# A change to a kernel

A Trainium2 kernel in raw Bass. Each change is traced through the code before it is run; then its result is given, and at the end why.

## The inputs

From the reference program:

~~~python
D_MODEL = 1024
BATCH = 1
SEQ = 256
DEPTH = 2
CHUNK = 64
HEAD_DIM = 64
ATTN_WIDTH = D_MODEL // 2
RWKV_WIDTH = D_MODEL - ATTN_WIDTH
N_Q_HEADS = ATTN_WIDTH // HEAD_DIM
N_KV_HEADS = 2
GQA_GROUP = N_Q_HEADS // N_KV_HEADS
KV_WIDTH = N_KV_HEADS * HEAD_DIM
WINDOW = 128
WINDOW_CHUNKS = WINDOW // CHUNK
N_RWKV_HEADS = RWKV_WIDTH // HEAD_DIM
DECAY_LORA = max(32, int(round(1.8 * D_MODEL ** 0.5 / 32)) * 32)
AAA_LORA = max(32, int(round(1.8 * D_MODEL ** 0.5 / 32)) * 32)
GATE_LORA = max(32, int(round(0.6 * D_MODEL ** 0.8 / 32)) * 32)
RWKV_LNX_EPS = 64e-5
PEER_HEADS = 8
PEER_TOPK = 16
N_SUBKEYS = 128
N_EXPERTS = N_SUBKEYS * N_SUBKEYS
PEER_HALF = 128
PEER_TOKEN_BLOCK = 128
PLE_DIM = 256
NORM_EPS = 1e-6
NEG_INF = -1e30
OFF_Q = 0
OFF_K = OFF_Q + ATTN_WIDTH
OFF_V = OFF_K + KV_WIDTH
OFF_RWKV = OFF_V + KV_WIDTH
RWKV_IN = 3 * RWKV_WIDTH + DECAY_LORA + AAA_LORA + GATE_LORA
IN_WIDTH = OFF_RWKV + RWKV_IN
kernel_name = "hybrid_swa_rwkv7_peer_block"
~~~

The reference program's inputs, by name, type and shape:

~~~text
x: float32 [1, 256, 1024]
p: float32 [2, 1, 256, 256]
norm_mix: float32 [2, 1024]
w_in: float32 [2, 1024, 2592]
b_in: float32 [2, 2592]
attn_sinks: float32 [2, 8]
attn_out_norm: float32 [2, 512]
rwkv_mu: float32 [2, 1824]
rwkv_w0: float32 [2, 512]
rwkv_w_up: float32 [2, 64, 512]
rwkv_a0: float32 [2, 512]
rwkv_a_up: float32 [2, 64, 512]
rwkv_g_up: float32 [2, 160, 512]
rwkv_k_k: float32 [2, 512]
rwkv_k_a: float32 [2, 512]
rwkv_r_k: float32 [2, 8, 64]
rwkv_lnx_w: float32 [2, 512]
rwkv_lnx_b: float32 [2, 512]
w_out: float32 [2, 1024, 1024]
norm_ffn: float32 [2, 1024]
peer_wq: float32 [2, 1024, 2048]
peer_keys: float32 [2, 2, 128, 128]
peer_u: float32 [2, 16384, 1024]
peer_v: float32 [2, 16384, 1024]
norm_ple: float32 [2, 1024]
ple_proj: float32 [2, 256, 1024]
ple_gate: float32 [2, 1024, 1024]
norm_final: float32 [1024]
~~~

## The kernel

This version passes the check below. Parts that the changes do not touch are left out, as marked.

~~~python
from contextlib import ExitStack
import numpy as np
import concourse.bass as bass
from concourse import mybir
F32 = mybir.dt.float32
F32R = mybir.dt.float32r
F16 = mybir.dt.float16
U32 = mybir.dt.uint32
ALU = mybir.AluOpType
ACT = mybir.ActivationFunctionType
AX = mybir.AxisListType
P = 128
DEPTH, SEQ, D = 2, 256, 1024
TB = SEQ // P
KT = D // P
CHUNK, HD, NH, NKV = 64, 64, 8, 2
# ... lines 17 to 50 left out
K_ID, K_ONES, K_PMASK, K_LMASK, K_EYE, K_RESET, K_DIST0, K_DIST1, K_IOTA, K_IOTA16 = 0, 128, 256, 384, 768, 832, 1088, 1216, 1472, 1600
NCONST = 1616
LEVELS = 6
# ... lines 54 to 59 left out
def half(c):
    return slice(64 * c, 64 * c + 64)
# ... lines 62 to 66 left out
PROD_BANKS = (0, 1, 2, 3, 4, 5, 6, 7)
SCAN_ORDER = (0, 1, 2, 3, 5, 4, 7, 6)
B_SA, B_Y, B_RHS, B_ST = 0, 2, 4, 6
def two_groups(g):
    order = []
    for i in range(4):
        order += [(4 * g + i, 0), (4 * g + 4 + i, 1)]
    for i in range(4):
        order += [(4 * g + i, 1), (4 * g + 4 + i, 0)]
    return order
class Tile:
    def __init__(self, layer, slab, half, count, low, by_pool):
        self.layer, self.slab, self.half, self.count, self.low, self.by_pool = layer, slab, half, count, low, by_pool
# ... lines 80 to 85 left out
def hybrid_encoder(nc, x, w_slabs, peer_slabs, vecs, consts, p_t, g_final, out):
    with ExitStack() as ctx:
        def sem(name):
            return ctx.enter_context(nc.semaphore(name))
        first = (nc.sbuf_base + 31) // 32 * 8
        def place(name, at, shape, dt=F32):
            return nc.alloc_sbuf_tensor_at(name, [P] + shape, dt, offset=4 * (first + at))
# ... lines 93 to 96 left out
        cst = place("cst", 14336, [NCONST])
# ... lines 98 to 102 left out
        M = 19424
        high = place("high", M, [DEEP, D], F32R)
        low = place("low", M + DEEP * D, [DEEP, D], F32R)
        R = M + 8192
# ... lines 107 to 114 left out
        prods = place("prods", R + 1808, [TB * NH, 4, CHUNK])
        sw = place("sw", M - 16, [4, SEQ])
        csum = place("csum", M + 1008, [4, SEQ])
        wedge = place("wedge", M + 2032, [4, NCHUNK, CHUNK + 1])
        winv = place("winv", R + 20480, [4, SEQ])
        kk = place("kk", M + 5120, [4, SEQ])
        sqk = place("sqk", M + 6144, [4, SEQ])
# ... lines 122 to 130 stand in the diff
        sa = place("sa", R + 1536, [4, HD])
        yc = place("yc", R + 6144, [TB, 512])
        ysq = place("ysq", R + 7168, [TB, 512])
        ytmp = place("ytmp", R + 8192, [4, SEQ])
        lg0 = place("lg0", R + 10240, [NH, P])
        lg1 = place("lg1", R + 11264, [NH, 2 * P])
        PT0 = place("PT0", R + 13312, [NH, P])
        PT1 = place("PT1", R + 14336, [NH, 2, P])
        ar = place("ar", R + 11264, [4, TB, 2, P])
        bt = place("bt", R + 13312, [4, SEQ])
# ... lines 141 to 177 left out
        PS = ctx.enter_context(nc.psum_tensor("PS", [P, 8, 512], F32))
        ident = cst[:, K_ID:K_ID + P]
        ones2 = cst[:, K_ONES:K_ONES + P]
        iota = cst[:, K_IOTA:K_IOTA + NSUB]
        iota16 = cst[:, K_IOTA16:K_IOTA16 + TOPK]
        nil = zeros[:].bitcast(F16)[:, 0:P]
        nil512 = nil.unsqueeze(1).broadcast_to([P, 4, P])
# ... lines 185 to 194 left out
        in_x0, in_x1, in_c, in_c2, in_v, in_p, in_g, p_hi, p_lo = (sem(n) for n in ("in_x0", "in_x1", "in_c", "in_c2", "in_v", "in_p", "in_g", "p_hi", "p_lo"))
        filled = [sem(f"filled{i}") for i in range(RING)]
        part_hi, low_dve, low_pool, part_used = (sem(n) for n in ("part_hi", "low_dve", "low_pool", "part_used"))
        zeros_made = sem("zeros_made")
        sumsq, rms, xn_ready, xT_ps, hT_hi, hT_lo = (sem(n) for n in ("sumsq", "rms", "xn_ready", "xT_ps", "hT_hi", "hT_lo"))
        x_ready, out_ps, gate_ps = (sem(n) for n in ("x_ready", "out_ps", "gate_ps"))
        bq_ready, in_evac, mixed = (sem(n) for n in ("bq_ready", "in_evac", "mixed"))
        vtA_ps, vtA_ready, sc_ps, lg_made, nm_ready, p_ready = (sem(n) for n in ("vtA_ps", "vtA_ready", "sc_ps", "lg_made", "nm_ready", "p_ready"))
        pT_ps, pT_ready, pv_ps, ao_ready, ao_ssq, ao_ms, ao_rms, ao_normed, aoT_ps, yTa_hi, yTa_ready = (
            sem(n) for n in ("pT_ps", "pT_ready", "pv_ps", "ao_ready", "ao_ssq", "ao_ms", "ao_rms", "ao_normed", "aoT_ps", "yTa_hi", "yTa_ready"))
        lora_in, lora_ps, gates_ready, g_ready = (sem(n) for n in ("lora_in", "lora_ps", "gates_ready", "g_ready"))
        kk_ready = sem("kk_ready")
        sqk_ready, kss_ps, kss_max, knorm, rn_ps, csum_ready, decay_ready = (
# ... lines 208 to 215 stand in the diff
            sem(n) for n in ("yc_ready", "ysq_ready", "yv_ready", "ystd", "yn_ready", "yT_ps", "yg_ready", "yTr_hi", "yTr_ready"))
        q_ready, psc_ps, psc_ready = (sem(n) for n in ("q_ready", "psc_ps", "psc_ready"))
        bd_ready, bexp_ready, slot_ready, slot_ps, slot_T = (sem(n) for n in ("bd_ready", "bexp_ready", "slot_ready", "slot_ps", "slot_T"))
        parts_made, repeated = sem("parts_made"), sem("repeated")
        is_i2_made, hots_made, spread_ps, gates_summed, gated = (sem(n) for n in ("is_i2_made", "hots_made", "spread_ps", "gates_summed", "gated"))
        ga_ready, w_hi, w_lo, peer_ps = (sem(n) for n in ("ga_ready", "w_hi", "w_lo", "peer_ps"))
        sgm_ready, ple_sum = (sem(n) for n in ("sgm_ready", "ple_sum"))
        out_ready, out_done = sem("out_ready"), sem("out_done")
        dve_step, act_step, pool_step = sem("dve_step"), sem("act_step"), sem("pool_step")
# ... lines 225 to 232 left out
        def _(sp):
            for tb in range(TB):
                sp.dma_start(xres[:, tb], x[:, tb]).then_inc((in_x0, in_x1)[tb], 16)
            sp.dma_start(cst[:, 0:K_PMASK], consts[:, 0:K_PMASK]).then_inc(in_c, 16)
# ... lines 237 to 255 left out
            for L in range(DEPTH):
                for n in range(S_PEER + RING):
# ... lines 258 to 261 left out
                    if L == 0 and n == 1:
                        sp.dma_start(cst[:, K_PMASK:], consts[:, K_PMASK:]).then_inc(in_c2, 16)
# ... lines 264 to 269 left out
                with sp.Fori(0, DVE_U // (2 * RING)) as i:
# ... lines 271 to 273 left out
                with sp.Fori(0, (S_VV - S_UV) // RING) as i:
# ... lines 275 to 277 left out
                with sp.Fori(0, (S_PLE - S_VV) // RING - 1) as i:
# ... lines 279 to 291 left out
        def _(pool):
# ... lines 293 to 295 left out
            steps = [1]
            def link(ins):
                steps[0] += 1
                ins.then_inc(pool_step, 1)
                pool.wait_ge(pool_step, steps[0])
            def norm(r):
                for tb in range(TB):
                    pool.wait_ge(sumsq, TB * r + tb + 1)
                    link(pool.tensor_scalar(rstd[:, tb:tb + 1], ssq[:, tb:tb + 1], EPS, None, ALU.add))
                    pool.tensor_tensor(rstd[:, tb:tb + 1], rstd[:, tb:tb + 1], minus_half, ALU.pow).then_inc(rms, 1)
            for L in range(DEPTH):
                norm(3 * L)
                pool.wait_ge(ao_ms, L + 1)
                pool.tensor_tensor(arstd, assq, minus_half.broadcast_to([P, TB]), ALU.pow).then_inc(ao_rms, 1)
                pool.wait_ge(kss_max, L + 1)
# ... lines 311 to 327 stand in the diff
                    pool.wait_ge(part_hi, tile.count + 1)
                    b = tile.count % DEEP
                    pool.tensor_tensor(low[:, b], raw(tile.slab, tile.half), high[:, b].bitcast(F32), ALU.subtract).then_inc(low_pool, 1)
                def split_tile(half, place, count, j):
                    pool.wait_ge(part_hi, count + 1)
                    b = (c0[L] + j) % DEEP
                    pool.tensor_tensor(low[:, b], ring[:, place, half * D:(half + 1) * D], high[:, b].bitcast(F32), ALU.subtract).then_inc(low_pool, 1)
                with pool.Fori(0, POOL_U // 8) as i:
# ... lines 336 to 340 left out
        def _(act):
            steps = [0]
            def link(ins):
                steps[0] += 1
                ins.then_inc(act_step, 1)
                act.wait_ge(act_step, steps[0])
            def split(tile):
# ... lines 348 to 350 left out
                act.copy(high[:, tile.count % DEEP], raw(tile.slab, tile.half)).then_inc(part_hi, 1)
# ... lines 352 to 365 left out
            for L in range(DEPTH):
# ... lines 367 to 377 left out
                if L == 0:
                    act.wait_ge(in_p, 16)
                    act.copy(pTh[:], praw[:]).then_inc(p_hi, 1)
                def exps(tb):
# ... lines 382 to 386 left out
                    act.activation(asink[:, tb * NH:(tb + 1) * NH], asink[:, tb * NH:(tb + 1) * NH], ACT.Exp).then_inc(p_ready, 1)
                def evacuate_pT(n):
                    act.wait_ge(pT_ps, 6 * L + n + 1)
                    src = PS[:, PT_BANKS[n]]
                    if n < 2:
                        act.copy(PT0[:, 4 * n:4 * n + 4], src.rearrange("p (a b) -> p a b", a=4)).then_inc(pT_ready, 1)
                    else:
                        act.copy(PT1[:, 2 * (n - 2):2 * (n - 1)], src.rearrange("p (a c b) -> p a c b", a=2, c=2)).then_inc(pT_ready, 1)
                for m in range(IN_TILES):
# ... lines 396 to 407 left out
                    if m == 8:
                        act.wait_ge(vtA_ps, L + 1)
                        act.copy(vtA[:], PS[:, 0, 0:TB * P]).then_inc(vtA_ready, 1)
# ... lines 411 to 442 left out
                act.copy(gT[:], PS[:, 2:4].rearrange("p a (b c) -> p (a b) c", b=2)).then_inc(g_ready, 1)
                ends = wedge[:, :, :, CHUNK].rearrange("p t c -> p c t")
                act.wait_ge(decay_ready, 2 * L + 1)
                act.copy(wend[0:64], ends[0:64])
                act.copy(wend[64:128, :, 0:2], ends[64:128, :, 2:4])
                act.copy(wend[64:128, :, 2:4], ends[64:128, :, 0:2]).then_inc(wend_ready, 1)
                def token_order(n):
                    act.wait_ge(tok_ps, 2 * (3 * L + n + 1))
                    act.copy((vtok, btok, ktok)[n][:], PS[:, TOK_BANKS[n]:TOK_BANKS[n] + 2]).then_inc(tok_ready, 1)
                token_order(0)
                act.wait_ge(bonus_ps, L + 1)
# ... lines 454 to 469 stand in the diff
                quarter = lambda v, c: v[:, c // 2, (c % 2) * 256:(c % 2 + 1) * 256]
                def square(c):
                    act.wait_ge(yc_ready, NCHUNK * L + c + 1)
                    act.activation(quarter(ysq, c), quarter(yc, c), ACT.Square, scale=HD ** -0.5).then_inc(ysq_ready, 1)
                def root(c):
                    act.wait_ge(yv_ready, NCHUNK * L + c + 1)
                    act.activation(gvar[:, 4 * c:4 * c + 4], gvar[:, 4 * c:4 * c + 4], ACT.Sqrt).then_inc(ystd, 1)
                for c in range(NCHUNK):
                    act.wait_ge(sa_ps, 2 * (NCHUNK * L + c + 1))
                    act.copy(sa[:].rearrange("p (a b) d -> p a (b d)", a=2), PS[:, B_SA:B_SA + 2, 0:128]).then_inc(sa_ready, 1)
# ... lines 480 to 484 left out
                    act.copy(quarter(ytok, c).rearrange("p (a b) -> p a b", a=2), PS[:, B_Y:B_Y + 2, 0:128]).then_inc(y_ready, 1)
# ... lines 486 to 488 left out
                for n in range(2):
                    split(projection_tile(L, "out", 4 + n))
                    act.wait_ge(yg_ready, 2 * L + n + 1)
                    act.copy(hTh[:, 4 + 2 * n:6 + 2 * n], ytmp[:, 2 * n:2 * n + 2]).then_inc(yTr_hi, 1)
# ... lines 493 to 501 left out
                def split_tile(count, j, place, half, fill):
                    act.wait_ge(part_used, c0[L] + count - DEEP + 1)
                    act.wait_ge(filled[place], fill)
                    act.copy(high[:, (c0[L] + j) % DEEP], ring[:, place, half * D:(half + 1) * D]).then_inc(part_hi, 1)
                def split_u(i, j):
                    split_tile(8 * i + j, j, j // 2 % RING, j % 2, 16 * fills(L, S_PEER + j // 2) + 16 * i)
                def scores_out(m):
                    act.wait_ge(psc_ps, HC * L + m + 1)
                    act.copy(sc[:, :, m], PS[:, m % 4, 0:SEQ].rearrange("p (a b) -> p a b", a=TB)).then_inc(psc_ready, 1)
                for m in range(HC):
                    tile = projection_tile(L, "wq", m)
                    act.wait_ge(part_used, tile.count + 1)
                    act.copy(qT[:, m], PS[:, 4 + m % 4, 0:SEQ]).then_inc(q_ready, 1)
# ... lines 515 to 527 left out
                def split_w(s, place, j, v_before):
                    act.wait_ge(part_used, c0[L] + 1 + v_before)
                    act.copy(WH[:, j % 2:j % 2 + 1], GA[:, bass.ds(place, 1)]).then_inc(w_hi, 1)
                g0 = NGROUPS * NQ * L
                def repeat(g, group, b):
# ... lines 533 to 535 left out
                    act.copy(repeats[:, b], decoded[:, :, tokens].unsqueeze(3).broadcast_to([P, 4, GROUP, REP])).then_inc(repeated, 1)
# ... lines 537 to 624 left out
        def _(dve):
            steps = [0]
            def link(ins):
                steps[0] += 1
                ins.then_inc(dve_step, 1)
                dve.wait_ge(dve_step, steps[0])
            def split(tile):
                dve.wait_ge(part_hi, tile.count + 1)
                b = tile.count % DEEP
                dve.tensor_tensor(low[:, b], raw(tile.slab, tile.half), high[:, b].bitcast(F32), ALU.subtract).then_inc(low_dve, 1)
            def norm(r, gain, meanwhile=None):
                for tb in range(TB):
                    dve.wait_ge(rms, TB * r + tb + 1)
                    dve.tensor_scalar(xn[:, tb], xres[:, tb], rstd[:, tb:tb + 1], None, ALU.mult).then_inc(xn_ready, 1)
# ... lines 639 to 641 left out
            def transposed_lows(r, gain):
                for k in range(KT):
                    dve.wait_ge(hT_hi, KT * r + k // 2 * 2 + 2)
                    dve.scalar_tensor_tensor(hTl[:, k], PS[:, k // 2, (k % 2) * SEQ:(k % 2 + 1) * SEQ], gain[:, k:k + 1],
                                             hTh[:, k].bitcast(F32), ALU.mult, ALU.subtract).then_inc(hT_lo, 1)
            def bc(col, n):
                return col.unsqueeze(2).broadcast_to([P, col.shape[1], n])
            for L in range(DEPTH):
# ... lines 650 to 659 left out
                if L == 0:
                    dve.wait_ge(p_hi, 1)
                    dve.tensor_tensor(pTl[:], praw[:], pTh[:].bitcast(F32), ALU.subtract).then_inc(p_lo, 1)
                    dve.wait_ge(in_c2, 16)
                    dve.tensor_copy(iota_half[:], iota)
                dve.tensor_scalar(bq8, V[:, C_BIN:C_BIN + T_K], HD ** -0.5, None, ALU.mult).then_inc(bq_ready, 1)
                dve.memset(fpad[:, :, 0:1], 0.0).then_inc(dve_step, 1)
                steps[0] += 1
                dve.wait_ge(dve_step, steps[0])
# ... lines 669 to 683 left out
                for m in range(IN_TILES):
# ... lines 685 to 707 left out
                    elif m == 16:
                        for tb in range(TB):
# ... lines 710 to 714 left out
                            dve.tensor_tensor(ao[:, tb].rearrange("p (h d) -> p h d", h=NH),
                                              PS[:, 1 + tb].rearrange("p (h d) -> p h d", h=NH),
                                              bc(aden[:, c], HD), ALU.mult).then_inc(ao_ready, 1)
                    elif m == 18:
                        dve.wait_ge(ao_ssq, TB * (L + 1))
                        dve.tensor_scalar(assq, assq, 1.0 / 512, EPS, ALU.mult, ALU.add).then_inc(ao_ms, 1)
                        dve.wait_ge(ao_rms, L + 1)
                        for tb in range(TB):
                            ins = dve.tensor_scalar(ao[:, tb], ao[:, tb], arstd[:, tb:tb + 1], None, ALU.mult)
                        ins.then_inc(ao_normed, 1)
                for t in range(4):
                    ins = dve.tensor_scalar(kk[:, t], fm[:, 4 + t], V[:, C_KK + t:C_KK + t + 1], None, ALU.mult)
                link(ins)
                dve.tensor_tensor(sqk[:], kk[:], kk[:], ALU.mult).then_inc(sqk_ready, 1)
                dve.memset(wedge[:, :, :, 0:1], 1.0)
                for k in range(4):
                    dve.wait_ge(yTa_hi, 4 * L + k // 2 * 2 + 2)
                    ins = dve.scalar_tensor_tensor(hTl[:, k], PS[:, AOT_BANKS[k // 2], (k % 2) * SEQ:(k % 2 + 1) * SEQ], V[:, C_AN + k:C_AN + k + 1],
                                                   hTh[:, k].bitcast(F32), ALU.mult, ALU.subtract)
                ins.then_inc(yTa_ready, 1)
                dve.wait_ge(kss_ps, L + 1)
                dve.tensor_scalar(knrm, PS[:, 6, 0:TB * NH], 1e-24, None, ALU.max).then_inc(kss_max, 1)
                dve.wait_ge(gates_ready, 2 * L + 1)
                for t in range(4):
                    ins = dve.tensor_tensor_scan(csum[:, t], cst[:, K_RESET:K_RESET + SEQ], sw[:, t], 0.0, ALU.mult, ALU.add)
                ins.then_inc(csum_ready, 1)
                dve.wait_ge(gates_ready, 2 * L + 2)
                for t in range(4):
                    ins = dve.tensor_scalar(kmod[:, t], avec[:, t], 1.0, V[:, C_KA + t:C_KA + t + 1], ALU.subtract, ALU.mult)
                link(ins)
                link(dve.scalar_tensor_tensor(kmod[:], kmod[:], 1.0, fm[:, 4:8], ALU.add, ALU.mult))
                for t in range(4):
                    ins = dve.scalar_tensor_tensor(rkprod[:, t], fm[:, t], V[:, C_RK + t:C_RK + t + 1], kmod[:, t], ALU.mult, ALU.mult)
                ins.then_inc(rk_ready, 1)
                dve.wait_ge(rn_ps, L + 1)
                link(dve.tensor_tensor(kk[:], kk[:], PS[:, 6:8].rearrange("p a (b c) -> p (a b) c", b=2), ALU.mult))
                dve.tensor_tensor(bvec[:], kk[:], avec[:], ALU.mult).then_inc(dve_step, 1)
                steps[0] += 1
                bvec_made = steps[0]
                halves = lambda t: t[:].rearrange("p a (b c s) -> p (a b) c s", b=TB, c=2)
                edges = wedge[:].rearrange("p t (b c) s -> p (t b) c s", b=TB)
                arv = ar[:].rearrange("p a b q (c s) -> p (a b) q c s", c=2)
                dve.wait_ge(decay_ready, 2 * L + 1)
                dve.scalar_tensor_tensor(arv[:, :, 0], halves(kk), -1.0, edges[:, :, :, 0:CHUNK], ALU.mult, ALU.mult)
                dve.wait_ge(dve_step, bvec_made)
                dve.wait_ge(decay_ready, 2 * (L + 1))
                dve.tensor_tensor(bt[:], bvec[:], winv[:], ALU.mult).then_inc(bkt_ready, 1)
# ... lines 762 to 767 stand in the diff
                    dve.wait_ge(prod_ps, 8 * L + n + 1)
                    s, q = 8 * (n // 2 % 2) + n % 2, n // 4
# ... lines 770 to 800 stand in the diff
                    if part == 0:
                        dve.wait_ge(y_ready, NCHUNK * L + c + 1)
                        link(dve.tensor_reduce(gmean[:, cs], y4, AX.X, ALU.add))
                        link(dve.tensor_scalar(gmean[:, cs], gmean[:, cs], -1.0 / HD, None, ALU.mult))
                        dve.tensor_tensor(yc4, y4, bc(gmean[:, cs], HD), ALU.add).then_inc(yc_ready, 1)
                    elif part == 1:
                        dve.wait_ge(ysq_ready, NCHUNK * L + c + 1)
                        link(dve.tensor_reduce(gvar[:, cs], ysq4, AX.X, ALU.add))
                        dve.tensor_scalar(gvar[:, cs], gvar[:, cs], LNX_EPS, None, ALU.add).then_inc(yv_ready, 1)
                    else:
                        dve.wait_ge(ystd, NCHUNK * L + c + 1)
                        link(dve.reciprocal(gvar[:, cs], gvar[:, cs]))
                        dve.tensor_tensor(yc4, yc4, bc(gvar[:, cs], HD), ALU.mult).then_inc(yn_ready, 1)
                dve.wait_ge(wend_ready, L + 1)
                for c in range(NCHUNK):
                    dve.wait_ge(rhs_ps, 2 * (NCHUNK * L + c + 1))
                    dve.tensor_copy(rhs[:].rearrange("p (a b) d -> p a (b d)", a=2), PS[:, B_RHS:B_RHS + 2, 0:128]).then_inc(rhs_ready, 1)
                    if c == 0:
                        split(projection_tile(L, "out", LEVELS - 3))
# ... lines 820 to 829 left out
                    decay = wend[:, c].rearrange("p (a b) -> p a b", a=2).unsqueeze(3).broadcast_to([P, 2, 2, HD])
                    if c:
                        link(dve.tensor_tensor(state, pairs(ST[:, (c - 1) % 2]), gain, ALU.add))
                        dve.tensor_tensor(state, state, decay, ALU.mult).then_inc(st_ready, 1)
                    else:
                        dve.tensor_tensor(state, gain, decay, ALU.mult).then_inc(st_ready, 1)
# ... lines 836 to 844 left out
                for n in range(2):
# ... lines 846 to 852 left out
                    dve.tensor_tensor(ytmp[:, ts], ytmp[:, ts], gT[:, ts], ALU.mult).then_inc(yg_ready, 1)
# ... lines 854 to 875 left out
                def split_tile(count, j, place, half):
                    dve.wait_ge(part_hi, c0[L] + 1 + count)
                    b = (c0[L] + j) % DEEP
                    dve.tensor_tensor(low[:, b], ring[:, place, half * D:(half + 1) * D], high[:, b].bitcast(F32), ALU.subtract).then_inc(low_dve, 1)
# ... lines 880 to 898 left out
                for tb in range(TB):
# ... lines 900 to 907 left out
                    dve.tensor_tensor(s3, bestv[:], bestv[:, :, 0:1].broadcast_to([P, PH, TOPK]), ALU.subtract).then_inc(bd_ready, 1)
# ... lines 909 to 921 left out
                dve.tensor_tensor(s3, s3, bc(gsum, TOPK), ALU.mult).then_inc(slot_ready, 1)
# ... lines 923 to 926 left out
                def one_hots(g, b, chunk):
# ... lines 928 to 932 left out
                    dve.tensor_tensor(is_i2[:, b, :, 0:width].rearrange("p t (a c) -> p t a c", c=REP),
                                      iotas[:, start // REP:(start + width) // REP].unsqueeze(1).broadcast_to([P, GROUP, width // REP, REP]),
                                      repeats[:, b, 1].unsqueeze(2).broadcast_to([P, GROUP, width // REP, REP]), ALU.is_equal).then_inc(is_i2_made, 1)
# ... lines 936 to 939 left out
                    dve.tensor_tensor(hot2[:, b, :, :, 0:width].rearrange("p q t (a c) -> p q t a c", c=REP),
                                      is_i2[:, b, :, 0:width].rearrange("p t (a c) -> p t a c", c=REP).unsqueeze(1).broadcast_to([P, 2, GROUP, width // REP, REP]),
                                      repeats[:, b, 2:4].unsqueeze(3).broadcast_to([P, 2, GROUP, width // REP, REP]), ALU.mult).then_inc(hots_made, 1)
                def apply_gates(g, group, b, chunk):
                    start, width = place_of(STARTS[chunk]), WIDTHS[chunk]
                    acts = GA[:, start:start + width, bass.ds(GROUP * group, GROUP)]
                    if chunk == 1:
                        dve.wait_ge(gates_summed, NGROUPS * (L - 1) + 1 + g)
                        dve.scalar_tensor_tensor(acts, acts, 1 / GATE_UP, gate_sum[:], ALU.mult, ALU.mult).then_inc(gated, 1)
                    else:
                        dve.wait_ge(spread_ps, g0 + 1 + g)
                        dve.scalar_tensor_tensor(acts, acts, 1 / GATE_UP, PS[:, 4 + b, 0:GROUP * width].rearrange("p (t i) -> p i t", t=GROUP), ALU.mult, ALU.mult).then_inc(gated, 1)
                def sum_gates(g, b):
                    dve.wait_ge(spread_ps, g0 + 1 + g)
                    dve.tensor_reduce(gate_sum[:], PS[:, 4 + b].rearrange("p (t q i) -> p i t q", t=GROUP, q=2), AX.X, ALU.add).then_inc(gates_summed, 1)
# ... lines 955 to 1040 left out
            for tb in range(TB):
                dve.wait_ge(rms, TB * 3 * DEPTH + tb + 1)
                dve.scalar_tensor_tensor(obuf[:, tb], xres[:, tb], rstd[:, tb:tb + 1], gfin[:], ALU.mult, ALU.mult).then_inc(out_ready, 1)
        @block.tensor
        def _(pe):
            mm = pe.matmul
# ... lines 1047 to 1103 left out
            for L in range(DEPTH):
# ... lines 1105 to 1211 left out
                for n in range(2):
                    ins = mm(PS[:, 2 + n], ones2, rkprod[:, 2 * n:2 * n + 2].rearrange("p a b -> p (a b)"), start=True, stop=True)
# ... lines 1214 to 1216 left out
                token_order(1, bt)
                def chunk_products(q, u):
                    for i in range(4):
                        for odd, c in ((0, 0), (1, 0), (0, 1), (1, 1)):
                            h, r = 2 * i + odd, half(odd)
                            ins = mm(PS[half(side(h, c)), PROD_BANKS[4 * q + 2 * u + odd], i * P:(i + 1) * P],
                                     (bt, kt)[q][r, i, u * P + 64 * c:u * P + 64 * c + 64], ar[r, i, u, :, half(c)], start=True, stop=True)
                            if i == 3 and c == 1:
                                ins.then_inc(prod_ps, 1)
# ... lines 1226 to 1236 left out
                def columns(s):
                    return slice(CHUNK * (s % 4), CHUNK * (s % 4 + 1))
                def scan(bank, c, left, right, start, stop, done=None):
                    for n, h in enumerate(SCAN_ORDER):
                        o = (skewed(h) % 2) * HD
                        out = half(h % 2) if bank == B_ST else half(side(h, c))
                        ins = mm(PS[out, bank + skewed(h) // 2, o:o + HD], left(h), right(h), start=start and h // 2 % 2 == 0, stop=stop,
# ... lines 1244 to 1246 left out
                at = lambda h, c: half(side(h, c))
                token = lambda v, c: lambda h: v[at(h, c), h % 2, c // 2 * 256 + h // 2 * HD:c // 2 * 256 + (h // 2 + 1) * HD]
                product = lambda q, c: lambda h: prods[at(h, c), c // 2 * NH + h, q]
                column = lambda v, c: lambda h: v[at(h, c), skewed(h)]
                state = lambda c: lambda h: ST[half(h % 2), (c - 1) % 2, skewed(h)]
                decayed = lambda q, c: lambda h: ar[half(h % 2), h // 2, c // 2, q, half(c % 2)]
                def values(c):
# ... lines 1254 to 1287 stand in the diff
                        scan(B_RHS, c, decayed(0, c), state(c), False, True, rhs_ps)
                        if c < NCHUNK - 1:
                            new_state(c)
                        pe.wait_ge(y_ready, NCHUNK * L + c)
                        scan(B_Y, c, decayed(1, c), state(c), True, False)
                    pe.wait_ge(rhs_ready, NCHUNK * L + c + 1)
                    scan(B_SA, c, lambda h: XT[at(h, c), c // 2 * NH + h], column(rhs, c), True, True, sa_ps)
                    if c < NCHUNK - 1:
                        values(c + 1)
# ... lines 1297 to 1299 left out
                    scan(B_Y, c, product(3, c), token(vtok, c), c == 0, False)
                    scan(B_Y, c, product(1, c), column(sa, c), False, True, y_ps)
                def transpose_y(tb, done=None):
                    pe.wait_ge(yn_ready, NCHUNK * L + 2 * tb + 2)
                    for h in (0, 2, 4, 6, 1, 3, 5, 7):
                        for c in (2 * tb, 2 * tb + 1):
                            r, t = half(side(h, c)), h // 2
                            o = (c % 2) * 256 + skewed(h) * HD
                            ins = mm(PS[half(h % 2), 4 + c % 2, t * P + tb * CHUNK:t * P + (tb + 1) * CHUNK], yc[r, tb, o:o + HD], ident[r, r], start=True, stop=True)
# ... lines 1309 to 1321 left out
                def key_scores(m):
# ... lines 1323 to 1326 left out
                    for tb in range(TB):
                        ins = mm(PS[:, m % 4, tb * P:(tb + 1) * P], qT[:, m, tb * P:(tb + 1) * P], keys, start=True, stop=True)
# ... lines 1329 to 1397 left out
                with pe.Fori(1, NGROUPS // 4) as i:
# ... lines 1399 to 1401 left out
                with pe.Fori(0, NGROUPS // 4) as i:
# ... lines 1403 to 1406 left out
                with pe.Fori(NGROUPS // 4, JOINT // 4) as i:
# ... lines 1408 to 1410 left out
                with pe.Fori(JOINT // 4, (JOINT + NGROUPS) // 4) as i:
# ... lines 1412 to 1414 left out
                with pe.Fori((JOINT + NGROUPS) // 4, NSUB // 4) as i:
                    for j in range(4):
                        spend(4 * i + j, j, j, low_dve, v0[L] + (JOINT + 1) + 4 * i + j)
                for n in range(4):
                    ins = mm(PS[:, n].rearrange("p (a b) -> p a b", a=4), nil, nil512, start=False, stop=True, skip_group_check=True)
# ... lines 1420 to 1430 left out
def shape_constants():
    c = np.zeros((P, NCONST), np.float32)
    i = np.arange(P)
    s, t = i[:, None], i[None, :]
    row, col = s % CHUNK, np.arange(CHUNK)[None, :]
    c[:, K_ID:K_ID + P] = s == t
    c[:, K_ONES:K_ONES + P] = s // HD == t // HD
    c[:, K_PMASK:K_PMASK + CHUNK] = row < col
# ... lines 1439 to 1445 stand in the diff
        q, key = q0 + i[:, None], np.arange(nk)[None, :]
        back = q // CHUNK - key // CHUNK
        c[:, k0:k0 + nk] = np.where((back >= 0) & (back <= 1), np.abs(q - key), 1e33)
    c[:, K_IOTA:K_IOTA + NSUB] = i[None, :]
    c[:, K_IOTA16:K_IOTA16 + TOPK] = np.arange(TOPK)[None, :]
    return c
def lay_out(a):
# ... lines 1453 to 1470 left out
    for L in range(DEPTH):
# ... lines 1472 to 1480 left out
        v += [cols(g("attn_out_norm")), np.broadcast_to(g("attn_sinks")[None], (P, NH))]
# ... lines 1482 to 1510 left out
~~~

## The check

Each version is built for the chip and then run in the instruction-level simulator with its race detector on. The run must end, and the outputs must be finite and agree with the reference within bounds. A version can fail by a data race, a semaphore race, a deadlock, NaN or inf, wrong values, a read of memory that it has not written, or a refusal by the build. The simulator fills memory that was never written with NaN and refuses most reads of bytes that still belong to an earlier tile.

## Change 1, to the kernel above

~~~diff
--- before.py
+++ after.py
@@ -122,9 +122,10 @@
         kmod = place("kmod", M + 6144, [4, SEQ])
         bvec = place("bvec", M + 8192, [4, SEQ])
         rkprod = place("rkprod", M + 3072, [4, SEQ])
-        Mt = (place("Mt0", R + 24064, [TB * NH, CHUNK]), place("Mt1", R + 10240, [TB * NH, CHUNK]))
-        X = (place("X0", M + 4096, [TB * NH, CHUNK]), place("X1", M + 7168, [TB * NH, CHUNK]))
-        PX = place("PX", R + 9216, [TB * NH, CHUNK])
+        Mone = place("Mone", R + 24064, [TB * NH, CHUNK])
+        PX = (place("PX0", M + 4096, [TB * NH, CHUNK]), place("PX1", M + 7168, [TB * NH, CHUNK]))
+        X = place("X", R + 9216, [TB * NH, CHUNK])
+        XS = place("XS", R + 10240, [TB * NH, CHUNK])
         XT = place("XT", R + 21504, [TB * NH, CHUNK])
         ytok = place("ytok", R, [TB, 512])
         rhs = place("rhs", R + 1024, [4, HD])
@@ -208,8 +209,8 @@
             sem(n) for n in ("sqk_ready", "kss_ps", "kss_max", "knorm", "rn_ps", "csum_ready", "decay_ready"))
         rk_ready, bonus_ps, bonus_ready, bkt_ready, tok_ps, tok_ready = (
             sem(n) for n in ("rk_ready", "bonus_ps", "bonus_ready", "bkt_ready", "tok_ps", "tok_ready"))
-        prod_ps, prod_ready, mt_ready, m_ps, xm_ready, px_ready, xpt_ps, x_ps, x_made = (
-            sem(n) for n in ("prod_ps", "prod_ready", "mt_ready", "m_ps", "xm_ready", "px_ready", "xpt_ps", "x_ps", "x_made"))
+        prod_ps, prod_ready, prod_raw, m_ps, xm_ready, px_ready, xpt_ps, x_ps, x_made, xs_ps, xs_made = (
+            sem(n) for n in ("prod_ps", "prod_ready", "prod_raw", "m_ps", "xm_ready", "px_ready", "xpt_ps", "x_ps", "x_made", "xs_ps", "xs_made"))
         rhs_ps, rhs_ready, sa_ps, sa_ready, y_ps, y_ready, st_ps, st_ready, wend_ready = (
             sem(n) for n in ("rhs_ps", "rhs_ready", "sa_ps", "sa_ready", "y_ps", "y_ready", "st_ps", "st_ready", "wend_ready"))
         yc_ready, ysq_ready, yv_ready, ystd, yn_ready, yT_ps, yg_ready, yTr_hi, yTr_ready = (
@@ -311,17 +312,6 @@
                 for tb in range(TB):
                     c = slice(tb * NH, (tb + 1) * NH)
                     pool.tensor_tensor(knrm[:, c], knrm[:, c], minus_half.broadcast_to([P, NH]), ALU.pow).then_inc(knorm, 1)
-                pool.wait_ge(in_c2, 16)
-                level = lambda lv, n: cst[:, K_LMASK + lv * CHUNK:K_LMASK + (lv + 1) * CHUNK].unsqueeze(1).broadcast_to([P, n, CHUNK])
-                for g in range(2):
-                    pool.wait_ge(prod_ready, 8 * L + 2 * g + 2)
-                    pool.tensor_tensor(Mt[1][:, 8 * g:8 * g + 8], prods[:, 8 * g:8 * g + 8, 0], level(1, 8), ALU.mult).then_inc(mt_ready, 1)
-                for lv in range(2, LEVELS):
-                    if lv == 2:
-                        pool.wait_ge(xm_ready, 4 * LEVELS * L + 4)
-                    else:
-                        pool.wait_ge(m_ps, 4 * (LEVELS - 1) * L + 4 * (lv - 2))
-                    pool.tensor_tensor(Mt[lv % 2][:], prods[:, :, 0], level(lv, 16), ALU.mult).then_inc(mt_ready, 1)
                 norm(3 * L + 1)
                 for k in range(WQ_DVE, HC):
                     tile = projection_tile(L, "wq", k)
@@ -454,16 +444,20 @@
                 act.copy(bonus_v[:], PS[:, 2:4].rearrange("p a (b c) -> p (a b) c", b=2)).then_inc(bonus_ready, 1)
                 token_order(1)
                 token_order(2)
-                four = lambda a: a.rearrange("p (a b) -> p a b", a=4)
-                for lv in range(LEVELS):
-                    for g in range(4 if lv else 0):
-                        act.wait_ge(m_ps, 4 * ((LEVELS - 1) * L + lv - 1) + g + 1)
-                        act.copy(PX[:, 4 * g:4 * g + 4], four(PS[:, g, 0:4 * CHUNK])).then_inc(px_ready, 1)
-                    if lv == LEVELS - 1:
-                        continue
-                    for g in range(4):
-                        act.wait_ge(x_ps, 4 * ((LEVELS - 1) * L + lv) + g + 1)
-                        act.copy(X[L][:, 4 * g:4 * g + 4], four(PS[:, g, 0:4 * CHUNK])).then_inc(x_made, 1)
+                for n in range(4, 8):
+                    act.wait_ge(prod_ps, 8 * L + n + 1)
+                    s = 8 * (n // 2 % 2) + n % 2
+                    act.copy(prods[:, s:s + 7:2, 2:4].rearrange("p s j b -> p s (j b)"),
+                             PS[:, PROD_BANKS[n]].rearrange("p (s b) -> p s b", s=4)).then_inc(prod_raw, 1)
+                pair = lambda v, g: v[:, 4 * g:4 * g + 8].rearrange("p (a b) c -> p a (b c)", a=2)
+                for lv in range(LEVELS - 1):
+                    n0 = 4 * ((LEVELS - 1) * L + lv)
+                    for g in (0, 2):
+                        act.wait_ge(x_ps, n0 + g + 2)
+                        act.copy(pair(X, g), PS[:, g:g + 2, 0:4 * CHUNK]).then_inc(x_made, 2)
+                        if g == 0:
+                            act.wait_ge(xs_ps, n0 + 2)
+                            act.copy(pair(XS, 0), PS[:, 4:6, 0:4 * CHUNK]).then_inc(xs_made, 2)
                     if lv:
                         split(projection_tile(L, "out", lv - 1))
                 act.activation(ahead, zeros[:, 0:1], ACT.Sqrt)
@@ -762,6 +756,7 @@
                 dve.tensor_tensor(arv[:, :, 1], fm[:, 0:4].rearrange("p a (b c s) -> p (a b) c s", b=TB, c=2), edges[:, :, :, 1:], ALU.mult).then_inc(bkt_ready, 1)
                 dve.tensor_tensor(kt[:], kmod[:], winv[:], ALU.mult).then_inc(bkt_ready, 1)
                 pm = cst[:, K_PMASK:K_PMASK + 2 * CHUNK].unsqueeze(1).broadcast_to([P, 4, 2 * CHUNK])
+                pm8 = cst[:, K_PMASK:K_PMASK + 2 * CHUNK].unsqueeze(1).broadcast_to([P, 8, 2 * CHUNK])
                 eye = cst[:, K_EYE:K_EYE + CHUNK].unsqueeze(1).broadcast_to([P, 8, CHUNK])
                 four = lambda a: a.rearrange("p (a b) -> p a b", a=4)
                 def product(n):
@@ -770,31 +765,44 @@
                     dve.tensor_tensor(prods[:, s:s + 7:2, 2 * q:2 * q + 2].rearrange("p s j b -> p s (j b)"),
                                       PS[:, PROD_BANKS[n]].rearrange("p (s b) -> p s b", s=4), pm, ALU.mult).then_inc(prod_ready, 1)
                 first_mask = cst[:, K_LMASK:K_LMASK + CHUNK].unsqueeze(1).broadcast_to([P, 8, CHUNK])
+                product(0)
+                product(1)
                 for g in range(2):
                     sets = slice(8 * g, 8 * g + 8)
+                    dve.wait_ge(prod_ready, 6 * L + 2 * g + 2)
+                    dve.tensor_tensor(Mone[:, sets], prods[:, sets, 0], eye, ALU.add).then_inc(dve_step, 1)
+                    steps[0] += 1
                     if g == 0:
-                        product(0)
-                        product(1)
-                    else:
+                        product(2)
+                    dve.wait_ge(dve_step, steps[0])
+                    dve.tensor_tensor(XT[:, sets], Mone[:, sets], first_mask, ALU.mult).then_inc(xm_ready, 2)
+                    if g == 0:
                         product(3)
-                    dve.wait_ge(prod_ready, 8 * L + 2 * g + 2)
-                    dve.tensor_tensor(Mt[0][:, sets], prods[:, sets, 0], first_mask, ALU.mult).then_inc(dve_step, 1)
-                    steps[0] += 1
-                    product(4 if g else 2)
-                    dve.wait_ge(dve_step, steps[0])
-                    dve.tensor_tensor(XT[:, sets], Mt[0][:, sets], eye, ALU.add).then_inc(xm_ready, 2)
-                for n in range(5, 8):
-                    product(n)
+                pair = lambda v, g: v[:, 4 * g:4 * g + 8].rearrange("p (a b) c -> p a (b c)", a=2)
+                def second_copies(lv):
+                    dve.wait_ge(xs_ps, 4 * ((LEVELS - 1) * L + lv) + 4)
+                    dve.tensor_copy(pair(XS, 2), PS[:, 6:8, 0:4 * CHUNK]).then_inc(xs_made, 2)
+                second_copies(0)
                 for lv in range(1, LEVELS):
+                    mask = cst[:, K_LMASK + lv * CHUNK:K_LMASK + (lv + 1) * CHUNK].unsqueeze(1).broadcast_to([P, 4, CHUNK])
                     for g in range(4):
-                        gs = slice(4 * g, 4 * g + 4)
-                        dve.wait_ge(xpt_ps, 4 * ((LEVELS - 1) * L + lv - 1) + g + 1)
-                        dve.tensor_tensor(XT[:, gs], XT[:, gs], four(PS[:, g, 0:4 * CHUNK]), ALU.add).then_inc(xm_ready, 1)
+                        dve.wait_ge(m_ps, 4 * ((LEVELS - 1) * L + lv - 1) + (g // 2 * 2 + 2))
+                        dve.tensor_tensor(PX[L][:, 4 * g:4 * g + 4], four(PS[:, g, 0:4 * CHUNK]), mask, ALU.mult).then_inc(px_ready, 1)
+                    if lv < LEVELS - 1:
+                        second_copies(lv)
+                    if lv in (1, 3):
+                        sets = slice(4 * (lv - 1), 4 * (lv - 1) + 8)
+                        dve.wait_ge(prod_raw, 4 * (L + 1))
+                        k_part = prods[:, sets, 2:4].rearrange("p s j b -> p s (j b)")
+                        dve.tensor_tensor(k_part, k_part, pm8, ALU.mult).then_inc(prod_ready, 1)
                     if lv == 2:
                         dve.wait_ge(bonus_ready, L + 1)
                         dve.tensor_tensor(bonus_v[:], bonus_v[:], fm[:, 8:12], ALU.mult)
                     if 2 <= lv < LEVELS - 1:
                         split(projection_tile(L, "out", lv - 2))
+                for g in range(4):
+                    dve.wait_ge(xpt_ps, 4 * L + (g // 2 * 2 + 2))
+                    dve.tensor_copy(XT[:, 4 * g:4 * g + 4], four(PS[:, g, 0:4 * CHUNK])).then_inc(xm_ready, 1)
                 def group_norm(c, part):
                     cs = slice(4 * c, 4 * c + 4)
                     y4, yc4, ysq4 = (v[:, c // 2, (c % 2) * 256:(c % 2 + 1) * 256].rearrange("p (h d) -> p h d", h=4) for v in (ytok, yc, ysq))
@@ -1254,34 +1262,53 @@
                     scan(B_RHS, c, product(2, c), token(vtok, c), True, c == 0, None if c else rhs_ps)
                 def new_state(c):
                     scan(B_ST, c, token(ktok, c), token(vtok, c), True, False)
-                for lv in range(LEVELS):
-                    if lv:
-                        for g in (0, 2):
-                            pe.wait_ge(mt_ready, 6 * L + (g // 2 + 1 if lv == 1 else 1 + lv))
-                            pe.wait_ge(x_made, 4 * ((LEVELS - 1) * L + lv - 1) + g + 2)
-                            for s, c in two_groups(g):
-                                ins = mm(PS[half(c), s // 4, columns(s)], Mt[lv % 2][half(c), s], X[L][half(c), s], start=True, stop=True)
-                                if (s, c) in ((4 * g + 3, 1), (4 * g + 7, 0)):
-                                    ins.then_inc(m_ps, 1)
-                        if lv == LEVELS - 1:
-                            pe.wait_ge(prod_ready, 8 * (L + 1))
-                            values(0)
-                            new_state(0)
-                        for g in (0, 2):
-                            pe.wait_ge(px_ready, 4 * ((LEVELS - 1) * L + lv - 1) + g + 2)
-                            for s, c in two_groups(g):
-                                ins = mm(PS[half(c), s // 4, columns(s)], PX[half(c), s], XT[half(c), s], start=True, stop=True)
-                                if (s, c) in ((4 * g + 3, 1), (4 * g + 7, 0)):
-                                    ins.then_inc(xpt_ps, 1)
-                    if lv == LEVELS - 1:
-                        continue
+                ends_group = lambda g, s, c: (s, c) in ((4 * g + 3, 1), (4 * g + 7, 0))
+                x0 = 4 * (LEVELS - 1) * L
+                def level_product(i):
                     for g in (0, 2):
-                        pe.wait_ge(xm_ready, 4 * (LEVELS * L + lv) + g + 2)
+                        pe.wait_ge(x_made, 4 * i + (x0 + g + 2))
+                        mm(PS[:, g, 0:CHUNK], nil, nil[:, 0:CHUNK], start=True, stop=True)
                         for s, c in two_groups(g):
-                            ins = mm(PS[half(c), s // 4, columns(s)], XT[half(c), s], ident[half(c), half(c)], start=True, stop=True)
-                            if (s, c) in ((4 * g + 3, 1), (4 * g + 7, 0)):
+                            ins = mm(PS[half(1 - c), s // 4, columns(s)], Mone[half(c), s], X[half(c), s], start=True, stop=True)
+                            if ends_group(g, s, c):
+                                ins.then_inc(m_ps, 1)
+                pe.wait_ge(prod_raw, 4 * (L + 1))
+                for g in (0, 2):
+                    pe.wait_ge(xm_ready, 8 * L + g + 2)
+                    for s, c in two_groups(g):
+                        ins = mm(PS[half(c), s // 4, columns(s)], XT[half(c), s], ident[half(c), half(c)], start=True, stop=True)
+                        if ends_group(g, s, c):
+                            ins.then_inc(x_ps, 1)
+                        ins = mm(PS[half(1 - c), 4 + s // 4, columns(s)], ident[half(c), half(c)], XT[half(c), s], start=True, stop=True)
+                        if ends_group(g, s, c):
+                            ins.then_inc(xs_ps, 1)
+                with pe.Fori(0, LEVELS - 2) as i:
+                    level_product(i)
+                    for g in (0, 2):
+                        pe.wait_ge(xs_made, 4 * i + (x0 + g + 2))
+                        mm(PS[:, g, 0:CHUNK], nil, nil[:, 0:CHUNK], start=True, stop=True)
+                        pe.wait_ge(px_ready, 4 * i + (x0 + g + 2))
+                        mm(PS[:, g, 0:CHUNK], nil, nil[:, 0:CHUNK], start=True, stop=True)
+                        for s, c in two_groups(g):
+                            o = half(1 - c)
+                            ins = mm(PS[half(c), s // 4, columns(s)], XS[o, s], PX[L][o, s], start=True, stop=True)
+                            if ends_group(g, s, c):
                                 ins.then_inc(x_ps, 1)
-                pe.wait_ge(xm_ready, 4 * LEVELS * (L + 1))
+                            ins = mm(PS[o, 4 + s // 4, columns(s)], PX[L][o, s], XS[o, s], start=True, stop=True)
+                            if ends_group(g, s, c):
+                                ins.then_inc(xs_ps, 1)
+                level_product(LEVELS - 2)
+                pe.wait_ge(prod_ready, 6 * (L + 1))
+                pe.wait_ge(xs_made, x0 + 4 * (LEVELS - 1))
+                values(0)
+                new_state(0)
+                for g in (0, 2):
+                    pe.wait_ge(px_ready, x0 + 4 * (LEVELS - 2) + g + 2)
+                    for s, c in two_groups(g):
+                        ins = mm(PS[half(c), s // 4, columns(s)], PX[L][half(1 - c), s], XS[half(1 - c), s], start=True, stop=True)
+                        if ends_group(g, s, c):
+                            ins.then_inc(xpt_ps, 1)
+                pe.wait_ge(xm_ready, 8 * (L + 1))
                 for c in range(NCHUNK):
                     if c:
                         pe.wait_ge(st_ready, (NCHUNK - 1) * L + c)
@@ -1439,7 +1466,9 @@
     c[:, K_PMASK + CHUNK:K_PMASK + 2 * CHUNK] = row <= col
     for lv in range(LEVELS):
         bs, bt = row >> lv, col >> lv
-        c[:, K_LMASK + lv * CHUNK:K_LMASK + (lv + 1) * CHUNK] = (bt % 2 == 1) & (bs == bt - 1)
+        if lv:
+            bs, bt = bt, bs
+        c[:, K_LMASK + lv * CHUNK:K_LMASK + (lv + 1) * CHUNK] = (bt % 2 == 1) & (bs == bt - 1) | (row == col)
     c[:, K_EYE:K_EYE + CHUNK] = row == col
     c[:, K_RESET:K_RESET + SEQ] = np.arange(SEQ)[None, :] % CHUNK != 0
     for k0, q0, nk in ((K_DIST0, 0, P), (K_DIST1, P, 2 * P)):
~~~

### Trace

1. The hunks in order.
   - Placements: Mt pair, X pair and PX become `Mone` (R+24064), `PX` pair (M+4096, M+7168), `X` (R+9216) and `XS` (R+10240), 1024 words each.
   - Semaphores: `mt_ready` goes; `prod_raw`, `xs_ps`, `xs_made` come.
   - Pool: the mask products go, with their waits on `in_c2`, `prod_ready`, `xm_ready`, `m_ps`.
   - ACT: raw copies of product banks 4..7 into `prods`, then X copies (banks 0..3) and XS copies of banks 4,5.
   - DVE: products 0..3, `Mone`, `XT`, XS copies of banks 6,7, masked `PX` from banks 0..3, late masking of the k part, and final `XT` copies.
   - PE: `level_product`, a Fori over four levels with X in banks 0..3 and XS in banks 4..7, `nil` matmuls, and the last product.
   - Constants: level masks gain the diagonal; those above 0 are transposed.

2. Space. Every new buffer takes a 1024-word range that an old one held. X ends at R+10240, where XS starts, and XS ends at R+11264, where `ar` starts. With R = M+8192, `high` and `low` being equal and DEEP inferred as 4, `low` slot 0 is M+4096 and slot 3 is M+7168. Can a DVE split write over PX[L] while PE still reads it? The old X[L] had these bytes too, but PX lives through the last product. Out tile 3 is split at c == 0, after DVE's `dve.wait_ge(xpt_ps, 4 * L + ...)` has reached 4L+4. Tiles 0..2 come earlier, and their counts rest on unprinted lines.

3. Algebra. X starts as XT.T, lower triangular. XS is XT in the opposite half. `Mone.T @ X`, masked to diagonal plus the odd-row block beside it, gives I + A_b X with A the strict part. Then `XS.T @ PX` = X + X A_b X, and `PX.T @ XS` is its transpose. The last product lands in half(c), as the scan reads it. The values are right if the operands are.

4. Counts, L=0. `xm_ready` takes 2, 2, then 1 four times: 8, against `8 * (L + 1)`. `prod_ready` takes four products and two late maskings: 6. `prod_raw` takes 4. `m_ps` takes 4 in each of five calls, and DVE's waits at lv=1 are 2,2,4,4 and at lv=5 18,18,20,20. `x_made` and `xs_made` reach 20 each. The first two agree with the final waits, and `xs_made` with x0+20.

5. Initial transposes. PE overwrites banks 4,5 after `prod_raw` 4, so ACT has read all four banks. It overwrites banks 0,1 after `xm_ready` 2, which follows products 0 and 1 on DVE, and banks 2,3 after 4, which follows product 3. These reuses are covered. Before the cross-half products, row tile c had written half(c) of the bank; the full-array `nil` matmul in `level_product` sits at that change of row tile, after `x_made` says the bank has been read.

6. Is `xs_made` unambiguous? ACT adds 2 for sets 0..7 and DVE adds 2 for sets 8..15, with nothing ordering the two increments. PE's g=0 wait at i=0 is for 2, and DVE's increment could raise the value to 2 first. However, PE has already waited for `x_made` 4 in `level_product`. ACT issues the second X copy after its XS copy, and the Trainium skill's PSUM page calls the ScalarE queue strict FIFO. So that path suggests ACT's XS data is there already. The shared semaphore is still awkward: different increments can cross the threshold. It remains a candidate for a semaphore-race report, though the bytes appear protected.

7. Now the loop body at i=0, g=0, L=0. `level_product(0)` leaves the M product in banks 0,1 (`m_ps` 2) and 2,3 (`m_ps` 4). DVE reads bank 0 by
   `dve.tensor_tensor(PX[L][:, 4 * g:4 * g + 4], four(PS[:, g, 0:4 * CHUNK]), mask, ALU.mult).then_inc(px_ready, 1)`.
   PE continues with
   `pe.wait_ge(xs_made, 4 * i + (x0 + g + 2))`,
   `mm(PS[:, g, 0:CHUNK], nil, nil[:, 0:CHUNK], start=True, stop=True)`,
   and only then `pe.wait_ge(px_ready, ...)`. The first `nil` writes all 128 partitions of bank 0, columns 0..63. Those are the columns of set 0's product, which DVE reads.

8. Does another wait order that write behind DVE's read? The `xs_made` 2 can be reached from ACT's copy of banks 4,5, before DVE touches the M product. DVE's own `second_copies(0)` stands before the lv=1 loop, so even `xs_made` 4 says nothing about PX. `x_made` is ACT's and precedes the M product. The only increment following the read is `px_ready`, waited for one line too late. The question stays open against every printed line.

9. Same place at g=2. `xs_made` 4 is already due and `px_ready` 2 covers banks 0,1 only, but `nil` writes bank 2 columns 0..63 before the wait for `px_ready` 4. DVE reads bank 2 for g=2 of PX. A middle trip, i=2: `xs_made` 10 comes from copies of level 2, while DVE's level-3 PX reads come after `second_copies(2)` in its own order. The same gap exists. The last trip, i=3, repeats it. Eight unordered writes occur per layer.

10. Effect. If `nil` lands before DVE's read, set 0 loses its products and diagonal in both halves. If it runs during the read, TensorE and VectorE are on one bank and quadrant together, which the Trainium skill's PSUM page says raises a collision and must be guarded by bank and quadrant. If it lands later, the values survive but nothing orders the accesses.

11. Remaining places. `values(0)` and `new_state(0)` reuse banks 4..7 after `xs_made` x0+20, so both readers are done. The last product overwrites banks 0..3 after `px_ready` x0+18 and x0+20, with no early `nil`. The late k maskings (lv 1 and 3) wait for `prod_raw`, and PE waits for `prod_ready` 6 before using them. The removed Pool wait on `in_c2` is covered by DVE's own for L == 0.

12. Weighing. The missing order on banks 0 and 2 exists on every schedule from the first Fori trip: one write and one read of the same PSUM bytes. The two-engine `xs_made` is second, since the preceding `x_made` wait covers its data. The forecast is a data race report on the PSUM bank between PE's first `nil` matmul and DVE's PX read.

Verdict before the run: it fails with a data race (chance of passing: 7 in 100).

### Result

The version failed with a data race.

~~~text
PsumBankConflict: PSUM bank conflict (core 0): PE WRITE(PS) and the earlier DVE READ(PS) both use PSUM bank 0, partitions 0-31, and nothing orders them: the earlier instruction is DVE instruction #138 and engine PE is only synchronized with DVE instructions through #136.
Prior Instruction I-4730 : DVE TensorTensor wait:S[m_ps]>=2 out=[dt.float32@PX0_80_set:[[1024, 128], [1, 256]]] in=[dt.float32@PS_set:[[4096, 128], [1, 256]], dt.float32@cst_53_set+448:[[1616, 128], [0, 4], [1, 64]]] op=AluOpType.mult  update:S[px_ready]++1
Current Instruction I-9582 :  PE Matmult wait:S[xs_made]>=R[PE_tmp_9541] out=[dt.float32@PS_set:[[4096, 128], [1, 64]]] in=[dt.float16@zeros_61_set:[[256, 128], [1, 64]], dt.float16@zeros_61_set:[[256, 128], [1, 128]]] start_tensor_calc=True stop_tensor_calc=True tile_size=(128, 128) tile_position=(0, 0) 
~~~

## Trying a fix

Step 7 found it: I-9582 is the first `nil`, released by `xs_made`; I-4730 is DVE #138, the bank 0 read, while PE knows DVE through #136. Step 9 covers bank 2. `px_ready` must precede both `nil` writes; step 6's shared `xs_made` needs the full level count.

~~~diff
--- before.py
+++ after.py
@@ -1286,7 +1286,7 @@
                     level_product(i)
                     for g in (0, 2):
-                        pe.wait_ge(xs_made, 4 * i + (x0 + g + 2))
+                        pe.wait_ge(px_ready, 4 * i + (x0 + g + 2))
                         mm(PS[:, g, 0:CHUNK], nil, nil[:, 0:CHUNK], start=True, stop=True)
-                        pe.wait_ge(px_ready, 4 * i + (x0 + g + 2))
+                        pe.wait_ge(xs_made, 4 * i + (x0 + 4))
                         mm(PS[:, g, 0:CHUNK], nil, nil[:, 0:CHUNK], start=True, stop=True)
                         for s, c in two_groups(g):
~~~

Each `px_ready` wait now covers DVE's reads of banks g and g+1 before either `nil`. The `xs_made` wait counts ACT's 2 and DVE's 2, so neither increment can stand in for the other. Both copies depend only on products issued before this trip, so no cycle appears. The remaining risk is a fault hidden so far, most likely in overlapping buffers whose uses are left out, or wrong values; the printed counts and algebra favour a pass. Chance of passing: 80 in 100.

The patched version passed the check.

The pass confirms that waiting for `px_ready` ahead of both `nil` matmuls cures the race; the patched version was not run on a chip. The cause says `xs_made` "needs the full level count"; it does not. With the new wait order, `x_made` covers ACT's copy and `px_ready` covers DVE's, so both increments precede the wait. No run tested that hunk alone. Given up: the first `nil` can no longer overlap DVE's masking of banks g and g+1.

## Why change 1 failed

The deciding rule is the Trainium skill's PSUM page: two engines on one bank and quadrant need an order, and by that page a chip raises a collision on overlap. Before the change no `nil` matmul stood in this part. The products that overwrote banks 0 to 3 came behind waits for `xm_ready`, `x_made` or `px_ready`, whose increments followed the reads of those banks. The failing order was not run on a chip.

The trace in hindsight. The forecast was right. Steps 7 and 8 decided it: they quote the early `nil`, identify `px_ready` as the only increment after the read, and predict the pair in the message. Steps 7, 8 and 9 hold. Recounted: `px_ready` is waited for too late on four trips times two values of g, which gives the eight writes of step 9.

Step 6 left open a race on the shared `xs_made`. Its `x_made` argument covers the ACT data, but at g=0 DVE's increment was ordered neither after the wait nor after ACT's. In the patched version DVE's copies stand before its PX reads, so the moved `px_ready` wait orders that increment too. The patched version also asks for the full count, so its pass does not tell whether the former wait would have been reported.

Step 2 rested in part on left-out lines for out tiles 0 to 2 and on an inferred DEEP. The message covers only bank 0; the g=2 writes were not reported separately, and in the patched version they too come after `px_ready`.

To carry over. When a dummy matmul is added ahead of real ones, treat it as a write to its whole output: check that it is ordered, by a wait ahead of it and not one behind it, after the other engines' last accesses to the bank and quadrants that it writes.
